# A change to a kernel

A Trainium2 kernel in raw Bass. Each change is traced through the code before it is run; then its result is given, and at the end why.

## The inputs

From the reference program:

~~~python
D_MODEL = 1024
BATCH = 1
SEQ = 1024
DEPTH = 1
ATT_HEADS = 16
ATT_HEAD_DIM = 64
KV_LATENT = 128
IDX_HEADS = 8
IDX_DIM = 64
TOPK_MAX = 256
Q_BLOCK = 128
REL_BUCKETS = 32
REL_MAX_DIST = 128
SSM_INNER = 2 * D_MODEL
SSM_HEAD_DIM = 64
SSM_HEADS = SSM_INNER // SSM_HEAD_DIM
SSM_GROUPS = 4
SSM_HEADS_PER_GROUP = SSM_HEADS // SSM_GROUPS
SSM_STATE = 128
SSM_CONV = 4
SSM_CHUNK = 128
SSM_XBC = SSM_INNER + 2 * SSM_GROUPS * SSM_STATE
FFN_DIM = 2816
FFN_CONV = 3
EPS = 1e-6
IN_SPLITS = (
    ATT_HEADS * ATT_HEAD_DIM,
    KV_LATENT,
    IDX_HEADS * IDX_DIM,
    IDX_DIM,
    IDX_HEADS,
    SSM_INNER,
    SSM_XBC,
    SSM_HEADS,
    D_MODEL,
    D_MODEL,
)
IN_COLS = sum(IN_SPLITS)
MEM_TOKENS = 256
ROPE_THETA = 10000.0
RMS_EPS = 1e-6
NEG_INF = -1e30
MLA_HEADS = 8
Q_LORA = 256
KV_LORA = 128
MLA_NOPE = 64
MLA_ROPE = 32
MLA_QK = MLA_NOPE + MLA_ROPE
MLA_V = 64
MLA_W = MLA_HEADS * MLA_V
DIFF_HEADS = 4
DIFF_D = 32
DIFF_V = 2 * DIFF_D
MEM_HEADS = 4
def setup_inputs(seed=0):
    out = dict(first_inputs(seed))
    for name, value in second_inputs(seed + 1).items():
        if name != "x":
            out[name + "_2"] = value
    return out
def setup_inputs(seed=0):
    import zlib
    import numpy as np
    out = dict(_drawn_inputs(seed))
    spreads = {}
    factors = {'kv_norm': 5.002,
     'conv_ssm_b': 6.474,
     'conv_ffn_b': 7.479,
     'norm_g_2': 8.0,
     'mla_q_norm_g_2': 8.0,
     'mla_kv_norm_g_2': 8.0,
     'mla_qn_g_2': 8.0,
     'mla_kn_g_2': 8.0,
     'diff_qn_g_2': 8.0,
     'diff_kn_g_2': 8.0,
     'diff_lambda_2': 3.97,
     'diff_subln_g_2': 8.0,
     'mem_norm_g_2': 8.0,
     'mem_qn_g_2': 8.0,
     'mem_kn_g_2': 8.0}
    for name, (base, spread) in spreads.items():
        noise = np.random.default_rng([zlib.crc32(name.encode()), seed]).standard_normal(out[name].shape)
        drawn = base * np.exp(spread * noise) if base else spread * noise
        out[name] = __import__('jax').numpy.asarray(drawn.astype(out[name].dtype))
    for name, factor in factors.items():
        out[name] = (out[name] * factor).astype(out[name].dtype)
    return out
~~~

## The kernel

This version passes the check below. Parts that the changes do not touch are left out, as marked.

~~~python
import math
from contextlib import ExitStack
import numpy as np
import concourse.bass as bass
from concourse import mybir
F32 = mybir.dt.float32
BF16 = mybir.dt.bfloat16
I32 = mybir.dt.int32
F32R = mybir.dt.float32r
ALU = mybir.AluOpType
ACT = mybir.ActivationFunctionType
AX = mybir.AxisListType
P = 128
S = 1024
D = 1024
TT = S // P
KT = D // P
# ... lines 18 to 29 left out
XT = (INNER + 2 * GROUPS * 128) // P
# ... lines 31 to 33 left out
MEMT = 256
MLAH, NOPE, ROPE, MQK = 8, 64, 32, 96
DH, DD = 8, 32
MEMH = 4
LAM0 = 0.8 - 0.6 * math.exp(-0.3 * 0)
THETA = 10000.0
BIG = 1e30
# ... lines 41 to 47 stand in the diff
    large = exact + (np.log(np.maximum(n, 1).astype(np.float32) / exact)
                     / math.log(REL_MAX / exact) * (BUCKETS - exact)).astype(np.int32)
# ... lines 50 to 53 left out
def hybrid_two_blocks(nc, t):
    ctx = ExitStack()
    with ctx:
        def sb(name, shape, dt=F32):
            return ctx.enter_context(nc.sbuf_tensor(name, shape, dt))
        def sem(name):
            return ctx.enter_context(nc.semaphore(name))
        arena_at = -(-nc.sbuf_base // 32) * 32
        arena = sb("arena", [P, 49 * Kf])
        rounded_tiles = {}
        def rounded(off):
            if off not in rounded_tiles:
                rounded_tiles[off] = nc.alloc_sbuf_tensor_at(f"rounded{off}", [P, Kf], F32R,
                                                             offset=arena_at + int(off * Kf) * 4)
            return rounded_tiles[off][:, :]
        def at(off, *shape):
            o, n = int(off * Kf), int(np.prod(shape))
            v = arena[:, o:o + n]
            if len(shape) == 2:
                v = v.rearrange("p (a b) -> p a b", b=shape[1])
            if len(shape) == 3:
                v = v.rearrange("p (a b c) -> p a b c", b=shape[1], c=shape[2])
            return v
# ... lines 77 to 79 left out
        after = scan[:, 1, :]
# ... lines 81 to 100 left out
        r_dqn, r_dkn = rows[:, 288:320], rows[:, 320:352]
        sub_gain, head_pair = rows[:, 352:353], rows[:, 354:356]
        r_mqn, r_mkn = rows[:, 416:480], rows[:, 480:544]
        ROWS = [("dt_bias", r_dtb), ("a_log", r_alog), ("d_skip", r_dskip),
                ("mla_qn_g_2", r_qn), ("mla_kn_g_2", r_kn), ("diff_qn_g_2", r_dqn),
# ... lines 106 to 128 left out
        tile_of, before = {}, {}
        ALL, FOR_SCORES, FOR_TURNED, FOR_SUMS = (0, 8), (0, 4), (4, 7), (7, 8)
        def bank(name, n=1, ring=ALL):
            lo, hi = ring
# ... lines 133 to 140 left out
        def psum_of(name):
            b, _, n = tile_of[name]
            return psum[:, b, :] if n == 1 else psum[:, b:b + n, :].rearrange("p a b -> p (a b)")
# ... lines 144 to 149 left out
        def written(name):
            return evacuated[tile_of[name][0]], tile_of[name][1] + 1
# ... lines 152 to 154 left out
        wslot_in = [sem(f"wslot_in{i}") for i in range(W_SLOTS + len(EXTRA_SLOTS))]
# ... lines 156 to 163 left out
        def weight(name, pieces, gate=0, split=False, extra=None):
# ... lines 165 to 174 left out
            order.append((name, i, earlier, [(base[:, 0:f * g].rearrange("p (a b) -> p a b", b=g)[:, :, lo:hi], src)
                                             for f, g, lo, hi, src in pieces], gate))
# ... lines 177 to 186 left out
        def parts_at(name, n):
            i = weights[name][0]
            return [rounded(slot_at(s))[:, 0:(Kf // n) * n].rearrange("p (a b) -> p a b", b=n) for s in (i + 1, i)]
# ... lines 190 to 193 left out
        def w_cols(name, w, k0, kn, lo, n, gate=0, split=False):
            weight(name, [(kn, n, 0, n, w[:, k0:k0 + kn, lo:lo + n])], gate, split)
        def w_wide(name, w, kn, lo, n, gate=0, split=False):
# ... lines 197 to 221 left out
        for half in range(2):
# ... lines 223 to 238 left out
        for c, (lo, n) in enumerate(IN2):
            w_wide(("in2", c), w_in2, 8, lo, n, split=True)
        for j in range(KT):
            w_cols(("z2", j), w_in2, 0, 8, O_Z2 + P * j, P, split=True)
# ... lines 243 to 249 stand in the diff
        consts_in = sem("consts_in")
        rows_in = sem("rows_in")
# ... lines 252 to 256 left out
        relu_used = sem("relu_used")
        exp_ready = sem("exp_ready")
# ... lines 259 to 264 stand in the diff
        hT_out = sem("hT_out")
        attT_out = sem("attT_out")
# ... lines 267 to 287 left out
        parts_made = sem("parts_made")
# ... lines 289 to 330 left out
        hAhi, hAlo = [[rounded(off + k) for k in range(KT)] for off in (16, 0)]
        gate_stage = at(37.5, 2, S)
        dtmp = [at(25 + 0.25 * n, TT * SSMH) for n in range(4)]
        probs1 = [at(off, S) for off in (25, 26, 27, 28, 39.9375)]
        PT_STEP = 384
        pT1 = (22, 36.3125)
        kshi, kslo = [[rounded(16 + 2 * n + m) for n in range(2)] for m in range(2)]
        qstack = [rounded(20 + n) for n in range(2)]
# ... lines 339 to 343 left out
        hBhi, hBlo = [[rounded(off + k) for k in range(KT)] for off in (8, 0)]
# ... lines 345 to 358 left out
        yhi, ylo = [[rounded(off + k) for k in range(2 * KT)] for off in (0, 16)]
        attTd = at(0, KT, S)
        ahi, alo = [[rounded(off + k) for k in range(KT)] for off in (16, 0)]
        mergedT = at(32, KT, S)
        mhi, mlo = [[rounded(off + k) for k in range(KT)] for off in (24, 32)]
# ... lines 364 to 367 left out
        h2hi, h2lo = [[rounded(off + k) for k in range(KT)] for off in (0, 8)]
        accF = [at(38 + n, S) for n in range(2)]
        actT = at(16, FT, S)
        act_parts = [[[rounded(off + n) for n in range(2)] for off in offs]
                     for offs in ((8, 10), (8, 38))]
# ... lines 373 to 376 left out
        h3hi, h3lo = [[rounded(off + k) for k in range(KT)] for off in (0, 16)]
        hs3, junkG = at(38, 2, D), at(24, D)
        pA, pB, zT = at(8, TT, 416), at(24, TT, 1024), at(32, KT, S)
# ... lines 380 to 385 left out
        cqT, ckv2T = at(41, 2, S), at(43, S)
        wuq, wukv = at(44, 2, 768), at(45.5, D)
# ... lines 388 to 398 stand in the diff
            stat_n[name] = len(stat_n) + 1
            stat_at[name] = (col, width)
# ... lines 401 to 452 left out
        for h in range(HEADS):
            for i in range(TT):
                r, j = 64 * (h % 2), h // 2
                units1.append(unit(
                    "a", i, i + 1, qstack[h % 2][:, i * P:(i + 1) * P],
                    lambda lo, hi, h=h: (kshi[h % 2][:, lo:hi], kslo[h % 2][:, lo:hi]),
                    lambda b, j=j: v[:, j, b * P:(b + 1) * P], h=h,
                    mask=strip[:, (7 - i) * P:S] if i < 2 else negmask[:, score_off[i]:score_off[i] + (i + 1) * P]))
        N1, N_MLA = len(units1), MLAH * TT
        subs2 = []
        for h in range(MLAH):
            for i in range(TT):
                subs2.append(unit(
                    "m", i, i + 1, qTm[0:MQK, h, i * P:(i + 1) * P],
                    lambda lo, hi, h=h: kTm[0:MQK, h, lo:hi],
                    lambda b, h=h: vM[:, b, (h // 2) * P:(h // 2 + 1) * P], h=h, mask=strip[:, (7 - i) * P:S]))
# ... lines 469 to 478 stand in the diff
            for i in (3, 7):
                r, j = 64 * (h % 2), h // 2
                subs2.append(unit(
                    "e", i, 2 * 4, [pB[r:r + 64, i - 3 + n, 768 + j * P:768 + (j + 1) * P] for n in range(4)],
                    kmT[r:r + 64, j, :],
                    lambda b, h=h: memkv[:, b, 256 + (h // 2) * P:256 + (h // 2 + 1) * P], h=h, four=len(subs2) % 3))
# ... lines 485 to 498 left out
        STEPS1 = max(summed_at1) + 2
        keys_at1 = {TT * h + 2 * m: (h + 1, m) for h in range(HEADS - 1) for m in range(2)}
# ... lines 501 to 521 stand in the diff
        @block.tensor
        def _(pe):
            def mm(out, lhsT, rhs, start=True, stop=True):
                return pe.matmul(out, lhsT, rhs, start=start, stop=stop)
# ... lines 526 to 528 left out
            def four(name, blocks, ring=ALL):
                out = bank(name, 1, ring)
                pe.wait_ge(*vacated(name))
                for n, src in enumerate(blocks):
                    last = tr(out[:, n * P:(n + 1) * P], src)
                last.then_inc(full(name), 1)
            def stationary_weights(name, wname, xT, half):
# ... lines 536 to 539 left out
                for k in range(KT):
                    last = mm(out, w[:, k, :], xT[:, k, half * 512:half * 512 + 512], k == 0, k == KT - 1)
# ... lines 542 to 544 left out
            def three(out, whigh, wlow, xhigh, xlow, first, last):
                mm(out, whigh, xlow, first, False)
                mm(out, whigh, xhigh, False, False)
                return mm(out, wlow, xhigh, False, last)
# ... lines 549 to 601 left out
            mm(out[0:HEADS, 0:384], relb[0:BUCKETS, :], onehot[0:BUCKETS, :]).then_inc(full("bias"), 1)
# ... lines 603 to 657 left out
            def keys_twice(h, half):
# ... lines 659 to 662 left out
                mm(out, uk_twice[h % 2], ckvT[:, half * 512:half * 512 + 512]).then_inc(full(name), 1)
            for half in range(2):
                keys_twice(0, half)
            for tt in range(TT):
                for half in range(2):
                    out = bank(("v", tt, half))
                    pe.wait_ge(*vacated(("v", tt, half)))
                    mm(out, ckvT[:, tt * P:(tt + 1) * P], uvT[:, half * 512:half * 512 + 512]).then_inc(full(("v", tt, half)), 1)
            for s in range(STEPS1):
# ... lines 672 to 693 left out
                if s in summing_at1:
                    n, b0 = summing_at1[s]
                    u, name = units1[n], sweep_of(units1[n])
                    first = 4 * (u["i"] // 4)
# ... lines 698 to 715 left out
            def ssd_front(c):
# ... lines 717 to 728 left out
                mm(out[:, SSMH:2 * SSMH], ones[:, :], adt[:, c, :]).then_inc(full(("ea", c)), 1)
            def ssd_carry(c, g):
# ... lines 731 to 734 left out
                mm(out, cT[:, g, here], state[:, g * 512:(g + 1) * 512]).then_inc(full(("yo", c, g)), 1)
            def ssd_tail(n):
# ... lines 737 to 744 left out
                if c < TT - 1:
# ... lines 746 to 748 left out
                    mm(out, btok[c % 2][:, g * P:(g + 1) * P], xds[n % 2]).then_inc(full(("st", c, g)), 1)
# ... lines 750 to 790 left out
            def memory():
# ... lines 792 to 798 left out
                for tt in range(2):
                    out = bank(("mem", tt))
                    pe.wait_ge(*vacated(("mem", tt)))
                    for k in range(KT):
                        last = mm(out, memT[:, k, tt * P:(tt + 1) * P], ws[k // 2][:, k % 2, :], k == 0, k == KT - 1)
# ... lines 804 to 831 left out
            four(("kmT",), [memkv[:, n % 2, (n // 2) * P:(n // 2 + 1) * P] for n in range(4)])
# ... lines 833 to 836 left out
            for c, (lo, n) in enumerate(IN2):
                token_rows_parts(("in2", c), n, 8, h3hi, h3lo, "h3" if c == 0 else None)
# ... lines 839 to 845 stand in the diff
            for k in range(3):
                for half in range(2):
                    four(("cqT", k, half), [pA[:, 4 * half + n, k * P:(k + 1) * P] for n in range(4)])
# ... lines 849 to 852 left out
            for tt in range(TT + 2):
                if tt < TT:
# ... lines 855 to 858 left out
                    for lo, hi in chunks(768):
                        for k in range(2):
                            last = mm(out[:, lo:hi], cqT[:, k, here], wuq[:, k, lo:hi], k == 0, k == 1)
# ... lines 862 to 865 left out
                    for lo, hi in chunks(D):
                        last = mm(out[:, lo:hi], ckv2T[:, here], wukv[:, lo:hi])
# ... lines 868 to 877 left out
                            last = tr(out[0:MQK, m * P:(m + 1) * P], src[(tt - 2) % 3][:, h * MQK:(h + 1) * MQK])
                        last.then_inc(full((key, tt - 2, half)), 1)
# ... lines 880 to 885 stand in the diff
                    pe.wait_ge(*vacated(name))
                    pe.wait_ge(*vacated(name, -1))
                    if u["ph"] == "e":
                        for n, q in enumerate(u["q"]):
                            last = mm(out[:, n * MEMT:(n + 1) * MEMT], q, u["k"])
                    else:
                        for lo, hi in chunks(u["nk"] * P):
                            last = mm(out[:, lo:hi], u["q"], u["k"](lo, hi))
                    last.then_inc(full(name), 1)
                if s in turned_at:
                    n = turned_at[s]
                    u = subs2[n]
                    probs = probs2[probs_slot(n)]
                    pe.wait_ge(probs_ready, N1 + blocks2.index(n) + 1)
                    for grp in range(last_group(u) + 1):
                        spots = [2 * m + grp for m in range(4)] if u["ph"] == "e" else range(4 * grp, min(4 * grp + 4, u["nk"]))
                        four(("T", N1 + n, grp), [probs[:, b * P:(b + 1) * P] for b in spots])
                if s in summed_at:
                    n = summed_at[s]
                    u, name = subs2[n], sweep_of(subs2[n])
                    first = 4 * (u["i"] // 4)
# ... lines 907 to 910 left out
                    keys = 2 if u["ph"] == "e" else u["nk"]
                    for b in range(keys):
# ... lines 913 to 930 stand in the diff
        @block.sync
        def _(sp):
# ... lines 933 to 974 left out
            ahead = {"w_uk": relative_bias, ("x", 0): tokens_again, ("so", 0, 1): gate_rows,
                     ("so", 1, 4): branch_inputs, (("o", 1), 0): residual, (("o2", 0), 0): mla_weights}
# ... lines 977 to 987 left out
            for tt in range(TT):
                sp.wait_ge(*written(("o2", 1, tt)))
# ... lines 990 to 992 left out
        def _(pool):
# ... lines 994 to 999 left out
            def split_weights(*names):
                for name in names:
                    n = 416 if name[0] == ("in2", 0) else P
                    raw = weight_at(name, n)
                    high_part, low_part = parts_at(name, n)
                    pool.wait_ge(*loaded(name))
                    pool.tensor_copy(high_part, raw)
# ... lines 1007 to 1012 stand in the diff
            pool.drain()
            pool.affine_select(out=ident[:, :], in_=ident[:, :], compare_op=ALU.not_equal, fill=1.0, base=0,
# ... lines 1015 to 1026 left out
            split_weights(*[("q", j) for j in range(8)])
            split_weights(*[(("z", c), k) for c in range(4) for k in range(0, 8, 2)])
            split_weights(*[("gate", g, j) for g in range(2) for j in range(KT)])
            end_phase(pool)
            pool.wait_ge(phase_done, 4 * 1)
            for h in range(HEADS):
# ... lines 1033 to 1036 left out
                if h in (6, 10, 14):
                    split_weights(("x", h // 4 - 1))
            end_phase(pool)
            split_weights(*[("x", j) for j in range(3, XT)])
# ... lines 1041 to 1066 left out
            split_weights(("so", 0, 0))
            end_phase(pool)
            pool.wait_ge(phase_done, 4 * 4)
            split_weights(*[("so", half, j) for half in range(2) for j in range(KT) if half or j])
            split_weights(*[("ao", j) for j in range(KT)])
            end_phase(pool)
            split_weights(*[(("o", c), k) for c in range(2) for k in range(0, 8, 2)])
            power(*[("h2", i) for i in range(TT)])
            end_phase(pool)
            for j in range(FT):
                split_weights(("up", j, 0), ("up", j, 1))
            end_phase(pool)
            for k in range(0, FT, 2):
                split_weights((("dn", 0), k))
                if k == 8:
                    power(("mem", 0), ("mem", 1))
            for k in range(0, 4, 2):
                split_weights((("dn", 1), k))
            power("memk")
            for k in range(4, FT, 2):
                split_weights((("dn", 1), k))
            split_weights(*[(("in2", 0), k) for k in (0, 2, 4)])
# ... lines 1089 to 1093 left out
            split_weights((("in2", 0), 6))
            split_weights(*[(("in2", 1), k) for k in range(0, 8, 2)])
            power("cc")
            split_weights(*[(("in2", 2), k) for k in range(0, 8, 2)])
            split_weights(*[("z2", j) for j in range(4)])
            power("dd")
            split_weights(*[("z2", j) for j in range(4, KT)])
            power("mqm")
            end_phase(pool)
            for tt in range(TT):
                power(("mq", tt), ("mk", tt))
                pool.drain()
                kh = ktok[tt % 3].rearrange("p (h c) -> p h c", c=MQK)
# ... lines 1107 to 1117 stand in the diff
            def copy(out, name, src=None, func=ACT.Copy, scale=1.0):
                act.wait_ge(*completed(name))
                src = psum_of(name) if src is None else src
                act.activation(out, src, func, scale=scale).then_inc(empty(name), 1)
            def high_part(out, src):
                return act.activation(out, src, ACT.Copy).then_inc(high_made, 1)
            def square_sum(name, src, junk, k=None):
                act.drain()
                ins = act.activation(junk, src, ACT.Square, accum_out=stat_of(name, k))
                return ins
            def scale_tile(name, key, src, buf, tt, first=False):
                if not first and tt >= 2:
# ... lines 1130 to 1132 left out
                act.activation(buf[:, tt % 2, :], src, ACT.Copy, scale=r).then_inc(scaled, 1)
            def index_inputs(half):
                here = slice(half * 512, half * 512 + 512)
                copy(kiT[:, here], ("ki", half))
                for j in range(4):
                    copy(qiT[:, j, here], ("qi", j, half))
# ... lines 1139 to 1153 left out
            for tt in range(TT):
                copy(craw[:, tt, :], ("c", tt), psum_of(("c", tt))[:, 0:168])
            act.wait_ge(mean_ready, stat_n["ckv"])
            n = 0
            for i in range(2, TT):
                for h in range(IDXH):
# ... lines 1160 to 1162 left out
                    copy(rel[:, n % 2, 0:nk], ("ix", i, h), psum_of(("ix", i, h))[:, 0:nk], ACT.Relu)
# ... lines 1164 to 1167 left out
            for half in range(2):
                copy(ckvT[:, half * 512:half * 512 + 512], ("ckvT", half), scale=cols[:, 1, 43:44])
            for key, dst in (("ukT", ukT), ("uvT", uvT)):
                for half in range(2):
                    copy(dst[:, half * 512:half * 512 + 512], (key, half))
            for j in range(8):
                copy(qT[:, j, :], ("q", j), scale=-HD ** -0.5)
            act.wait_ge(bias_out, 16)
            for n in range(4 * TT + 1):
                if n < 4 * TT:
                    if n >= 4:
                        act.wait_ge(z_out[n % 4], 16 * (n // 4))
                    copy(zbuf[:, n % 4, :], ("z", n // TT, n % TT), func=ACT.Silu)
# ... lines 1181 to 1205 left out
            def key_highs(h, half):
                act.wait_ge(*completed(("kk", h, half)))
                act.activation(kshi[h % 2][:, half * 512:half * 512 + 512], psum_of(("kk", h, half)),
                               ACT.Copy).then_inc(key_high[half], 1)
            def query_highs(h):
                r, j = 64 * (h % 2), h // 2
                act.activation(qstack[h % 2][r:r + 64, :], qT[r:r + 64, j, :], ACT.Copy).then_inc(query_high, 1)
# ... lines 1213 to 1215 left out
            for s in range(STEPS1):
# ... lines 1217 to 1225 left out
                if s in turned_at1:
# ... lines 1227 to 1230 left out
                    for grp in range(last_group(u) + 1):
# ... lines 1232 to 1234 left out
                        off = pT1_columns(u, 4 * grp) + (u["i"] % 4) * P / Kf
# ... lines 1236 to 1262 left out
            for n in range(NG + 4):
# ... lines 1264 to 1276 left out
                if 0 <= m < NG:
                    cc, gg = m // GROUPS, m % GROUPS
                    act.wait_ge(gated, m + 1)
                    ins = square_sum(("ssd", cc), yb[cc % 2][:, gg * 512:(gg + 1) * 512], junk, gg)
                    if gg == GROUPS - 1:
                        ins.then_inc(squared, 1)
                if n >= 6 and (n - 6) % GROUPS == 0:
                    cc = (n - 6) // GROUPS
                    act.wait_ge(*rooted(("ssd", cc)))
                    for gg in range(GROUPS):
                        y = yb[cc % 2][:, gg * 512:(gg + 1) * 512]
                        ins = act.activation(y, y, ACT.Copy, scale=stat_of(("ssd", cc), gg))
                    ins.then_inc(ynorm, 1)
                if n >= 7 and (n - 7) % GROUPS == 0:
                    cc = (n - 7) // GROUPS
                    for q in range(4):
                        act.wait_ge(*completed(("yt", cc, q)))
                        src = psum_of(("yt", cc, q))
                        for m in range(4):
                            ins = act.activation(yT[:, 4 * q + m, cc * P:(cc + 1) * P], src[:, m * P:(m + 1) * P], ACT.Copy,
                                                 scale=cols[:, 1, 4 * q + m:4 * q + m + 1])
                        ins.then_inc(empty(("yt", cc, q)), 1)
# ... lines 1299 to 1358 left out
            for k in range(FT):
# ... lines 1360 to 1362 left out
                if k == 1:
                    for tt in range(2):
                        copy(memkv[:, tt, :], ("mem", tt))
# ... lines 1366 to 1377 left out
                if k == 12:
                    act.wait_ge(angle, 1)
                    act.activation(trigT[3], trigT[1], ACT.Sin)
                    act.activation(trigT[4], trigT[1], ACT.Sin, scale=0.5)
                    act.activation(lam[:, 2:4], lam[:, 0:2], ACT.Exp).then_inc(trig, 1)
            copy(kmT.rearrange("p a b -> p (a b)"), ("kmT",))
# ... lines 1384 to 1401 left out
            for c in range(len(IN2)):
                for tt in range(TT):
                    name = ("in2", c, tt)
                    if c == 0:
                        copy(pA[:, tt, :], name, psum_of(name)[:, 0:416])
                    else:
# ... lines 1408 to 1419 stand in the diff
                for half in range(2):
                    dst = cqT[:, k, :] if k < 2 else ckv2T
                    copy(dst[:, half * 512:half * 512 + 512], ("cqT", k, half), scale=cols[:, 1, 40 + k:41 + k])
            for tt in range(TT + 2):
                if tt < TT:
# ... lines 1425 to 1428 left out
                    act.activation(qtok[tt % 3], src, ACT.Copy)
                    act.drain()
                    act.activation(src, src, ACT.Square).then_inc(sq_made, 1)
# ... lines 1432 to 1434 left out
                    act.activation(kh[:, :, 64:96], bc(krot[:, tt, :], MLAH, 1), ACT.Copy)
                    act.wait_ge(*completed(("ukv", tt)))
                    src = psum_of(("ukv", tt)).rearrange("p (h c) -> p h c", c=128)
                    act.activation(kh[:, :, 0:64], src[:, :, 0:64], ACT.Copy)
                    act.activation(vM[:, tt, :].rearrange("p (h c) -> p h c", c=64), src[:, :, 64:128], ACT.Copy)
                    act.drain()
                    act.activation(src[:, :, 0:64], src[:, :, 0:64], ACT.Square).then_inc(sq_made, 1)
                if tt < 2:
                    continue
                for half in range(2):
                    name = ("qTm", tt - 2, half)
                    copy(qTm[0:MQK, 4 * half:4 * half + 4, (tt - 2) * P:(tt - 1) * P], name,
                         psum_of(name)[0:MQK, :].rearrange("p (a b) -> p a b", b=P), scale=head_gain[0:MQK, 0:1])
            end_phase(act)
            act.wait_ge(phase_done, 4 * 9)
            for s in range(STEPS2):
                if s in turned_at:
# ... lines 1452 to 1457 left out
                    for grp in range(last_group(u) + 1):
                        name = ("T", N1 + n, grp)
                        if u["ph"] == "e":
                            copy(pT[:, grp, :], name)
                            continue
                        m = min(4, u["nk"] - 4 * grp)
                        copy(pT[:, 4 * grp:4 * grp + m, here], name,
                             psum_of(name)[:, 0:m * P].rearrange("p (a b) -> p a b", b=P))
                if s < len(subs2):
                    u, g = subs2[s], N1 + s
                    p = probs2[probs_slot(s)][:, 0:u["nk"] * P]
                    if u["ph"] == "e":
# ... lines 1470 to 1473 left out
                        for n in range(4):
                            ins = act.activation(p[:, n * MEMT:(n + 1) * MEMT], psum_of(("S", g))[:, n * MEMT:(n + 1) * MEMT],
                                                 ACT.Exp, scale=-1.0, bias=negmax4[u["four"]][:, n:n + 1],
                                                 accum_out=rsum4[u["four"]][:, n:n + 1])
                        act.drain()
                        act.sem_inc(empty(("S", g)), 1)
                        act.sem_inc(exp_ready, 1)
                    else:
# ... lines 1482 to 1491 stand in the diff
                        act.wait_ge(*written(("PV", "m", MLAH - 1, 1)))
                    else:
                        act.wait_ge(sub_gated, 1)
                    high_part(y2hi[k], zT[:, k, :])
            act.wait_ge(sub_gated, 2)
            high_part(y2hi[5], zT[:, 5, :])
            for k in (6, 7):
                act.wait_ge(*written(("PV", "e", 2 * (k - 6) + 1, 1)))
                high_part(y2hi[k], zT[:, k, :])
# ... lines 1501 to 1504 left out
        def _(dve):
            def tt_(out, a, b, op):
                return dve.tensor_tensor(out=out, in0=a, in1=b, op=op)
# ... lines 1508 to 1521 left out
            def low_part(name, out, src, high_part):
                dve.wait_ge(*high(name))
                return tt_(out, src, high_part.bitcast(F32), ALU.subtract).then_inc(parts_made, 1)
# ... lines 1525 to 1528 left out
            for m, r in enumerate(COL_ROWS):
                ins = dve.tensor_copy(cols[:, m, 0:r], src[:, m * P:m * P + r])
            ins.then_inc(empty("cols"), 1)
# ... lines 1532 to 1588 left out
            dve.tensor_scalar(f3, f2, 1.0, None, ALU.subtract).then_inc(dt_steps, 1)
# ... lines 1590 to 1608 left out
            def key_lows(h, half):
                here = slice(half * 512, half * 512 + 512)
                dve.wait_ge(key_high[half], h + 1)
                tt_(kslo[h % 2][:, here], psum_of(("kk", h, half)), kshi[h % 2][:, here].bitcast(F32),
                    ALU.subtract).then_inc(empty(("kk", h, half)), 1)
            def query_lows(h):
# ... lines 1615 to 1618 left out
                tt_(qstack[h % 2][other:other + 64, :], qT[r:r + 64, j, :], q_high, ALU.subtract).then_inc(stack_ready, 1)
# ... lines 1620 to 1660 left out
            for j in range(XT):
# ... lines 1662 to 1665 left out
                for m in (2, 1, 0):
                    dve.drain()
                    ins = stt(a[:, 3 - m:S], u[:, 0:S - 3 + m], cols[:, 0, m * XT + j:m * XT + j + 1], a[:, 3 - m:S],
                              ALU.mult, ALU.add)
                ins.then_inc(empty(("xc", j)), 1)
# ... lines 1671 to 1782 left out
            for j in range(FT):
                pair = [(actT[:, j, :], ("ug", j), j), (accF[j % 2], ("uv", j), FT + j)]
                for a, name, ch in pair:
                    if name == ("uv", FT - 1):
                        for k in range(2):
                            hi, lo = act_parts[0][k]
                            low_part(("act", 0, k), lo, actT[:, k, :], hi)
# ... lines 1790 to 1795 left out
                    for m in (1, 0):
                        if m == 0:
                            dve.drain()
                        ins = stt(a[:, 2 - m:S], u[:, 0:S - 2 + m], cols[:, 2, 44 * m + ch:44 * m + ch + 1], a[:, 2 - m:S],
                                  ALU.mult, ALU.add)
                    ins.then_inc(empty(name), 1)
# ... lines 1802 to 1804 left out
            for k in range(2, FT):
                hi, lo = act_parts[0][k % 2]
                low_part(("act", 0, k), lo, actT[:, k, :], hi)
# ... lines 1808 to 1815 left out
            for k in range(2):
                hi, lo = act_parts[1][k % 2]
                low_part(("act", 1, k), lo, actT[:, k, :], hi)
# ... lines 1819 to 1831 left out
            for tt in range(2):
                ins = tt_(km[:, tt], km[:, tt], bc(r_mkn, 4, 1), ALU.mult)
            ins.then_inc(sq_ready, 1)
# ... lines 1835 to 1840 stand in the diff
                dve.memset(head_pair[64 * half:64 * half + 64, half:half + 1], 1.0)
            freq = np.power(np.float32(THETA), -np.arange(0, ROPE, 2, dtype=np.float32) / np.float32(ROPE))
# ... lines 1843 to 1852 left out
            dve.tensor_scalar(turns, turns, magic, None, ALU.subtract)
# ... lines 1854 to 1859 left out
            for n in range(2):
                dve.tensor_tensor_reduce(out=dsq[:, 32 * n:32 * n + 32], in0=lamv[:, 2 * n, :], in1=lamv[:, 2 * n + 1, :],
                                         scale=1.0, scalar=0.0, op0=ALU.mult, op1=ALU.add, accum_out=lam[:, n:n + 1])
            dve.drain()
            dve.sem_inc(angle, 1)
            for k in range(2, FT):
                hi, lo = act_parts[1][k % 2]
                low_part(("act", 1, k), lo, actT[:, k, :], hi)
                if k == 18:
# ... lines 1869 to 1871 left out
                    tt_(lam[:, 4:5], lam[:, 3:4], lam[:, 2:3], ALU.subtract)
                    dve.drain()
                    dve.tensor_scalar(cosb, trigT[0], -2.0, 1.0, ALU.mult, ALU.add)
                    dve.tensor_scalar(lam[:, 4:5], lam[:, 4:5], LAM0, None, ALU.subtract)
# ... lines 1876 to 1894 left out
            for tt in range(TT):
                dve.wait_ge(*written(("in2", 0, tt)))
                for k, (lo, hi) in enumerate(((0, 256), (256, 384))):
                    dve.tensor_tensor_reduce(out=dsq[:, lo:hi], in0=pA[:, tt, lo:hi], in1=pA[:, tt, lo:hi], scale=1.0,
# ... lines 1899 to 1965 left out
            for tt in range(TT):
                q = heads(pB[:, tt, 768:1024], 4)
                ins = tt_(q, q, bc(r_mqn, 4, 1), ALU.mult)
            ins.then_inc(heads_ready, 1)
# ... lines 1970 to 2003 left out
            for s in range(STEPS2):
                n = s - 2
                if n in blocks2 and subs2[n]["ph"] == "e":
                    p = probs2[probs_slot(n)].rearrange("p (a b) -> p a b", b=MEMT)
                    r4 = rinv4[subs2[n]["four"]]
                    dve.wait_ge(exp_ready, N1 + n + 1)
                    dve.reciprocal(r4, rsum4[subs2[n]["four"]])
                    dve.drain()
                    tt_(p, p, bc(r4, MEMT), ALU.mult).then_inc(probs_ready, 1)
                elif n in blocks2:
                    u = subs2[n]
                    w = u["nk"] * P
                    p = probs2[probs_slot(n)][:, 0:w]
# ... lines 2017 to 2022 left out
                    else:
                        p0, r0 = probs2[probs_slot(n - 1)][:, 0:w], rinv[:, n % 8 - 1:n % 8]
# ... lines 2025 to 2029 left out
                if s - 1 in summed_at:
# ... lines 2031 to 2036 left out
                    if u["ph"] == "d":
                        dve.tensor_copy(odT[half, h // 2, here], o).then_inc(empty(name), 1)
# ... lines 2039 to 2041 left out
                if s < len(subs2):
# ... lines 2043 to 2046 left out
                    if u["ph"] == "e":
                        dve.tensor_reduce(negmax4[u["four"]], psum_of(name).rearrange("p (a b) -> p a b", b=MEMT),
                                          axis=AX.X, op=ALU.min).then_inc(maximum4, 1)
                    else:
                        if held is not None and not first_map(subs2[held]):
                            dve.wait_ge(*completed(("T", N1 + held, last_group(subs2[held]))))
                        dve.tensor_tensor_reduce(
                            out=probs2[probs_slot(s)][:, 0:w], in0=psum_of(name)[:, 0:w], in1=u["mask"], scale=1.0, scalar=3e38,
                            op0=ALU.add, op1=ALU.min, accum_out=negmax[:, s % 4:s % 4 + 1]).then_inc(empty(name), 1)
                for j in range(2):
                    sums = stat_of(("sub", j))
                    if s == pair_end[j] + 3:
                        dve.wait_ge(*completed(("ss", j)))
                        dve.tensor_copy(sums, psum_of(("ss", j))[:, 0:2 * TT]).then_inc(empty(("ss", j)), 1)
                        dve.drain()
# ... lines 2062 to 2068 stand in the diff
                            name, here = ("sr", j, half), slice(512 * half, 512 * half + 512)
                            dve.wait_ge(*completed(name))
                            stt(odT[:, j, here], psum_of(name), sub_gain, odT[:, j, here],
                                ALU.mult, ALU.mult).then_inc(empty(name), 1)
# ... lines 2073 to 2078 stand in the diff
            for k in (5, 6, 7):
                low_part(("y2", k), y2lo[k], zT[:, k, :], y2hi[k])
            end_phase(dve)
            dve.wait_ge(back_in[3], 16)
            for c in range(2):
                for tt in range(TT):
                    add_to(xo, "o2", c, tt)
# ... lines 2086 to 2102 left out
~~~

## The check

Each version is built for the chip and then run in the instruction-level simulator with its race detector on. The run must end, and the outputs must be finite and agree with the reference within bounds. A version can fail by a data race, a semaphore race, a deadlock, NaN or inf, wrong values, a read of memory that it has not written, or a refusal by the build. The simulator fills memory that was never written with NaN and refuses most reads of bytes that still belong to an earlier tile.

## Change 1, to the kernel above

~~~diff
--- before.py
+++ after.py
@@ -41,7 +41,7 @@
 LOW, TAKEN, SPLIT = -3e38, -3.4e38, -3.2e38
 Kf = 1024
 W_SLOTS = 8
-EXTRA_SLOTS = (12, 13, 14, 15)
+EXTRA_SLOTS = (12, 13)
 def bucket_table():
     n = np.maximum(255 - np.arange(384), 0)
     exact = BUCKETS // 2
@@ -243,7 +243,7 @@
         w_o2 = kp(t["w_out_2"][0])
         for c in range(2):
             for k in range(0, 8, 2):
-                first = c == 0 and k < 4
+                first = c == 0 and k < 2
                 weight((("o2", c), k), [(2, 512, 0, 512, w_o2[:, k:k + 2, 512 * c:512 * c + 512])],
                        ("PV", "m", MLAH - 1, 1) if first else PH_OUT2, True, k if first else None)
         x_in = [sem(f"x_in{i}") for i in range(TT)]
@@ -259,6 +259,9 @@
         probs_ready = sem("probs_ready")
         sub_squared = sem("sub_squared")
         sub_spread = sem("sub_spread")
+        map_high = sem("map_high")
+        map_low = sem("map_low")
+        map_parts = sem("map_parts")
         sub_gated = sem("sub_gated")
         phase_done = sem("phase_done")
         z_out = [sem(f"z_out{i}") for i in range(4)]
@@ -388,11 +391,12 @@
         qtok, ktok = [[at(off, 768) for off in offs] for offs in ((46.5, 48, 8), (47.25, 11.25, 8.75))]
         krot, kr_mean = dtbuf[:, :, 1, :], stat[:, 226:234]
         htmp = at(48.75, 256)
-        probs2 = [at(off, S) for off in (47, 48, 8, 9, 10, 11)] + [at(off, S) for off in range(8)]
+        probs2 = [at(off, S) for off in (47, 48, 8, 9, 10, 11)] + [at(off, S) for off in range(6)]
+        maps = [[rounded(16 + 4 * n + m) for m in range(4)] for n in range(2)]
         pT2 = [at(41, 4, 512), at(43, 8, 512)]
-        odT, odsq, rs_wide = at(16, 2, S), at(18, 2, S), at(20, 2, TT, P)
+        odT, odsq, rs_wide = at(14, 2, S), at(6, S), at(7, TT, P)
         xo = at(24, TT, D)
-        y2hi, y2lo = [[rounded(off) for off in offs] for offs in ((8, 9, 10, 11, 22, 23, 0, 1), range(32, 32 + KT))]
+        y2hi, y2lo = [[rounded(off) for off in offs] for offs in ((8, 9, 10, 11, 47, 48, 0, 1), range(32, 32 + KT))]
         stat_col, stat_n, stat_at = {}, {}, {}
         squared_n = {}
         def chain(name, col, width, by_act=False):
@@ -469,10 +473,9 @@
         for h in range(DH // 2):
             for i in range(TT):
                 for m in (2 * h, 2 * h + 1):
-                    r, j = 32 * (m % 4), m // 4
                     subs2.append(unit(
-                        "d", i, i + 1, pB[r:r + 32, i, j * P:(j + 1) * P],
-                        lambda lo, hi, r=r, j=j: pB[r:r + 32, lo // P:hi // P, 256 + j * P:256 + (j + 1) * P],
+                        "d", i, i + 1, maps[h % 2][m % 2][:, i * P:(i + 1) * P],
+                        lambda lo, hi, h=h, m=m: maps[h % 2][2 + m % 2][:, lo:hi],
                         lambda b, h=h: pB[:, b, 512 + (h // 2) * P:512 + (h // 2 + 1) * P], h=h, m=m,
                         mask=strip[:, (7 - i) * P:S]))
         for h in range(MEMH):
@@ -501,21 +504,27 @@
         queries_at1 = {TT * h + 2: h + 1 for h in range(HEADS - 1)}
         split_at1 = {16 * j + 15 + PV_LAG1 + 13: j for j in range(KT - 1)}
         def probs_slot(n):
-            return n % 6 if n < N_MLA else 6 + (n - N_MLA) % 8
+            return n % 6 if n < N_MLA else 6 + (n - N_MLA) % 6
         def held_by(s):
-            return s - 6 if 6 <= s < N_MLA else s - 8 if s >= N_MLA + 8 else None
+            return s - 6 if 6 <= s < N_MLA or s >= N_MLA + 6 else None
         def sweep_before(n):
             done = [m for m in sweeps2 if m < n and subs2[m]["i"] // 4 == subs2[n]["i"] // 4]
             return sweep_of(subs2[done[-1]]) if done else None
         turned_at = {n + T_LAG: n for n in blocks2}
         summed_at = {n + PV_LAG: n for n in sweeps2}
         STEPS2 = len(subs2) + PV_LAG + 2
+        halved_at = {N_MLA + 16 * (h - 1): h for h in range(DH // 2)}
+        mapped_at = {N_MLA + 16 * (h - 1) + 4 + n: (h, n) for h in range(DH // 2) for n in range(8)}
         pair_end = {j: max(n for n in sweeps2 if subs2[n]["ph"] == "d" and subs2[n]["h"] == 2 * j + 1) + PV_LAG + 1
                     for j in range(2)}
         y2_at = {N_MLA + 12 + 3 * k: k for k in range(4)}
         y2_at[pair_end[0] + 11] = 4
         def last_group(u):
             return (u["nk"] - 1) // 4
+        def map_source(h, side):
+            return pB[:, :, 256 * side + 64 * h:256 * side + 64 * h + 64].rearrange("p t (m c) -> p t m c", c=DD)
+        def map_part(h, side, m, lo, hi):
+            return maps[h % 2][2 * side + m].rearrange("p (t c) -> p t c", c=P)[:, :, lo:hi]
         def end_phase(eng):
             eng.drain()
             eng.sem_inc(phase_done, 1)
@@ -839,7 +848,7 @@
             for j in range(KT):
                 stationary_parts(("z2", j), [("z2", j)], h3hi, h3lo)
             pe.wait_ge(heads_ready, 3)
-            for x in (0, 1, 2, 3, 6, 7):
+            for x in (6, 7):
                 for half in range(2):
                     four(("dT", x, half), [pB[:, 4 * half + n, x * P:(x + 1) * P] for n in range(4)])
             end_phase(pe)
@@ -880,6 +889,9 @@
             end_phase(pe)
             pe.wait_ge(phase_done, 4 * 9)
             for s in range(STEPS2):
+                if s - N_MLA in range(0, 16 * (DH // 2), 16):
+                    for n in range(8):
+                        pe.wait_ge(*written(("map", (s - N_MLA) // 16, n)))
                 if s < len(subs2):
                     u, name = subs2[s], ("S", N1 + s)
                     out = bank(name, 1 if u["nk"] <= 4 else 2)
@@ -913,18 +925,23 @@
                         lo = max(0, b - first) * P if u["ph"] != "e" else 0
                         last = mm(out[:, lo:512], u["v"](b), pT[:, b, lo:512], b == 0, b == keys - 1)
                     last.then_inc(full(name), 1)
+                if s in mapped_at:
+                    h, n = mapped_at[s]
+                    pe.wait_ge(map_parts, h + 1)
+                    x = maps[h % 2][n // 2].bitcast(F32)
+                    four(("map", h, n), [x[:, (4 * (n % 2) + m) * P:(4 * (n % 2) + m + 1) * P] for m in range(4)])
                 for j in range(2):
                     if s == pair_end[j] + 2:
                         pe.wait_ge(sub_squared, j + 1)
                         out = bank(("ss", j))
                         pe.wait_ge(*vacated(("ss", j)))
                         for tt in range(TT):
-                            last = mm(out[:, 2 * tt:2 * tt + 2], odsq[:, j, tt * P:(tt + 1) * P], head_pair)
+                            last = mm(out[:, 2 * tt:2 * tt + 2], odsq[:, tt * P:(tt + 1) * P], head_pair)
                         last.then_inc(full(("ss", j)), 1)
                     if s == pair_end[j] + 8:
                         pe.wait_ge(sub_spread, j + 1)
                         for half in range(2):
-                            four(("sr", j, half), [rs_wide[:, j, 4 * half + n, :] for n in range(4)])
+                            four(("sr", j, half), [rs_wide[:, 4 * half + n, :] for n in range(4)])
             end_phase(pe)
             for c in range(2):
                 token_rows_parts(("o2", c), 512, 8, y2hi, y2lo, "y2" if c == 0 else None)
@@ -1007,6 +1024,13 @@
                     pool.drain()
                     pool.tensor_tensor(out=low_part, in0=raw, in1=high_part.bitcast(F32),
                                        op=ALU.subtract).then_inc(weights_split, 1)
+            def repeat_parts(h):
+                pool.wait_ge(map_low, h + 1)
+                for m in range(2):
+                    pool.tensor_copy(map_part(h, 0, m, 64, P), map_part(h, 0, m, 0, 64))
+                    pool.tensor_copy(map_part(h, 1, m, 32, 64), map_part(h, 1, m, 0, 32))
+                    ins = pool.tensor_copy(map_part(h, 1, m, 96, P), map_part(h, 1, m, 64, 96))
+                ins.then_inc(map_parts, 1)
             for m, value in ((head_gain, 1.0), (ident, 0.0), (tri, 1.0), (after, 1.0), (ones, 1.0), (strip, 0.0), (future, 0.0),
                              (neghalf, -0.5)):
                 pool.memset(m if m is future else m[:, :], value)
@@ -1107,11 +1131,15 @@
                 pool.tensor_tensor(out=kh, in0=kh, in1=bc(stat_of(("mk", tt)), MQK), op=ALU.mult).then_inc(keys_scaled, 1)
             end_phase(pool)
             pool.wait_ge(phase_done, 4 * 9)
-            split_weights(*[(("o2", 0), k) for k in (0, 2)])
+            for h in range(2):
+                repeat_parts(h)
+            split_weights((("o2", 0), 0))
+            for h in range(2, DH // 2):
+                repeat_parts(h)
             power(("sub", 0), ("sub", 1))
             end_phase(pool)
             pool.wait_ge(phase_done, 4 * 10)
-            split_weights(*[(("o2", 0), k) for k in (4, 6)])
+            split_weights(*[(("o2", 0), k) for k in (2, 4, 6)])
             split_weights(*[(("o2", 1), k) for k in range(0, 8, 2)])
         @block.scalar
         def _(act):
@@ -1408,12 +1436,11 @@
                         copy(pB[:, tt, 512 * (c - 1):512 * c], name)
             for j in range(KT):
                 copy(zT[:, j, :], ("z2", j), func=ACT.Silu)
-            for x in (0, 1, 2, 3, 6, 7):
+            for x in (6, 7):
                 for half in range(2):
                     name = ("dT", x, half)
-                    scale = -DD ** -0.5 if x < 2 else 1.0 if x < 4 else -64 ** -0.5
                     copy(pB[:, 4 * half:4 * half + 4, x * P:(x + 1) * P], name,
-                         psum_of(name).rearrange("p (a b) -> p a b", b=P), scale=scale)
+                         psum_of(name).rearrange("p (a b) -> p a b", b=P), scale=-64 ** -0.5)
             end_phase(act)
             act.wait_ge(phase_done, 4 * 8)
             for k in range(3):
@@ -1482,10 +1509,19 @@
                         act.wait_ge(*written(("S", g)))
                         act.activation(p, p, ACT.Exp, scale=-1.0, bias=negmax[:, s % 4:s % 4 + 1],
                                        accum_out=rsum[:, s % 8:s % 8 + 1]).then_inc(exp_ready, 1)
+                if s in halved_at:
+                    h = halved_at[s]
+                    for side in range(2):
+                        for m in range(2):
+                            ins = act.activation(map_part(h, side, m, 0, 32), map_source(h, side)[:, :, m, :], ACT.Copy)
+                    ins.then_inc(map_high, 1)
+                if s - 1 in mapped_at:
+                    h, n = mapped_at[s - 1]
+                    copy(maps[h % 2][n // 2][:, 512 * (n % 2):512 * (n % 2) + 512], ("map", h, n))
                 for j in range(2):
                     if s == pair_end[j] + 1:
                         act.wait_ge(*written(("PV", "d", 2 * j + 1, 1)))
-                        act.activation(odsq[:, j, :], odT[:, j, :], ACT.Square).then_inc(sub_squared, 1)
+                        act.activation(odsq, odT[:, j, :], ACT.Square).then_inc(sub_squared, 1)
                 if s in y2_at:
                     k = y2_at[s]
                     if k < 4:
@@ -1835,6 +1871,7 @@
             dve.wait_ge(pos_in, 96)
             dve.tensor_scalar(head_gain[:, 0:1], head_gain[:, 0:1], -MQK ** -0.5, None, ALU.mult)
             dve.tensor_scalar(sub_gain, sub_gain, 1.0 - LAM0, None, ALU.mult)
+            dve.tensor_scalar(r_dqn, r_dqn, -DD ** -0.5, None, ALU.mult)
             dve.memset(head_pair, 0.0)
             dve.drain()
             for half in range(2):
@@ -2062,7 +2099,7 @@
                         mean(("sub", j), 64)
                     if s == pair_end[j] + 6:
                         dve.wait_ge(*rooted(("sub", j)))
-                        dve.tensor_copy(rs_wide[:, j, :, :].rearrange("p a (h c) -> p (a h) c", c=64),
+                        dve.tensor_copy(rs_wide.rearrange("p a (h c) -> p (a h) c", c=64),
                                         bc(sums, 64)).then_inc(sub_spread, 1)
                     if s == pair_end[j] + 9:
                         for half in range(2):
@@ -2073,6 +2110,14 @@
                             dve.drain()
                             ins = tt_(zT[:, 4 + j, here], zT[:, 4 + j, here], odT[:, j, here], ALU.mult)
                         ins.then_inc(sub_gated, 1)
+                if s - 1 in halved_at:
+                    h = halved_at[s - 1]
+                    dve.wait_ge(map_high, h + 1)
+                    for side, lo in ((0, 32), (1, 64)):
+                        for m in range(2):
+                            ins = tt_(map_part(h, side, m, lo, lo + 32), map_source(h, side)[:, :, m, :],
+                                      map_part(h, side, m, 0, 32).bitcast(F32), ALU.subtract)
+                    ins.then_inc(map_low, 1)
                 if s - 1 in y2_at:
                     k = y2_at[s - 1]
                     low_part(("y2", k), y2lo[k], zT[:, k, :], y2hi[k])
~~~

### Trace

1. The diff, hunk by hunk.
 - `EXTRA_SLOTS` drops 14 and 15; `first` becomes `k < 2`, so (o2,0),2 moves to the ordinary weight slots with gate `PH_OUT2`.
 - Three semaphores: `map_high`, `map_low`, `map_parts`.
 - `probs2` second set shrinks to 0..5. `maps` takes rounded 16..23. `odT` is at 14, `odsq` at 6, `rs_wide` at 7. `y2hi[4]`, `y2hi[5]` move from 22, 23 to 47, 48.
 - "d" units read `maps`; `probs_slot` and `held_by` use 6; `halved_at`, `mapped_at` and the map helpers are new.
 - PE: `dT` only for x = 6, 7; map transposes; waits every 16 steps; indices of `odsq` and `rs_wide`.
 - Pool: `repeat_parts`, new split order. ACT: high halves, map copies, fixed scale. DVE: `r_dqn` scaled, low halves.

2. Is the algebra right? Query columns are high 0:32, low 32:64, and 64:128 repeats 0:64. Key columns are high 0:32, high 32:64, low 64:96, low 96:128. A contraction over 128 gives qh·kh + ql·kh + qh·kl + ql·kl. The factor -DD^-0.5 leaves the `dT` copy and enters `r_dqn`. `map_source` takes 64h..64h+64 per side, which is the old column set for maps 2h and 2h+1. It closes.

3. Are map writes ordered? N_MLA = 64. For h = 0, ACT at s = 48 writes highs and increments `map_high`. DVE at s = 49 waits 1, writes lows and increments `map_low`. Pool waits 1, repeats, increments `map_parts`. PE at 52..59 waits 1 and transposes a half tile; ACT copies it back at 53..60 after `completed`. PE at s = 64 waits `written(("map", 0, n))` for all eight. For the last, h = 3, the high parts come at 96, the transposes at 100..107, the wait at 112. Every producer precedes its reader.

4. Can h = 2 overwrite `maps[0]` while h = 0 reads it? ACT writes at s = 80, after `act.wait_ge(*written(("S", g)))` for unit 80. DVE evacuated S(80) only after PE finished it, and the Trainium skill's TensorE page says matmuls complete in program order, so unit 79 is done. For h = 1 at s = 64, unit 63 is done in the same way. At s = 48 heads 0..5 of the MLA units are done. The places of `qTm` and `kTm` are left out; if one holds 16..23 by head, 16..19 are free at 48 and 20..23 at 64. No fault appears here.

5. Could the new waits lock? Pool runs repeats 0 and 1, then the split of (o2,0),0, then repeat 2. That split needs a load gated on the last MLA PV. PE needs repeat 2 at s = 84. ACT at s = 76 already waits on that PV for `y2_at`, so the PV comes in time in the passing schedule. No cycle.

6. `probs_slot` and `held_by`: unit 70 takes slot 6 + 0, and held is 64, the same slot. For 64..69 held is None, as at first use of the second set before. Six slots served the MLA units with the same lags. The e-branch wait is in lines left out. Closes on the printed lines.

7. Single `odsq` and `rs_wide`: ACT writes `odsq` for j = 1 after waiting for the PV of d head 3, which PE issued long after the ss matmuls of j = 0. DVE writes `rs_wide` for j = 1 after it waited for sr of j = 0. `odT` at 14..15 is first written after the first d PV, behind the MLA PVs on PE; the freed extra slots no longer receive DMA. Closes.

8. Operands: ACT, DVE and Pool write F32R tiles in SBUF, and Pool touches no PSUM. Transposes read `bitcast(F32)`; score matmuls have both sides F32R. DVE inputs all start at partition 0. Legal.

9. `y2hi[4]` at 47 and `y2hi[5]` at 48: who else uses them? `probs2[0]` and `probs2[1]` serve only units below 64, so phase 9 is clear: `y2hi[4]` is written at `pair_end[0] + 11`, and `pT2[1]` ends at 47. What of the weight ring in phase 10? `slot_at` is left out, so its range is derived. In the FFN phase weights stream through it, while `h2hi`, `h2lo` fill 0..15, `actT` at 16 holds FT = 22 tiles up to 38, and `accF` holds 38..39. The arena ends at 49. Eight slots of Kf, which `parts_at` addresses as `rounded(slot_at(s))`, then have only 40..48. Eight of those nine places must include 47 or 48. `probs1` at 39.9375 reaches 40.9375 while the x weights are already being split, which points to 41..48. The phase 8 tiles also begin at 41.

10. Does anything land there while y2 is live? After `phase_done` 4·10, the o2 weights gated by `PH_OUT2` load: (0,2), (0,4), (0,6), (1,0), (1,2), (1,4), (1,6). That is seven weights. `parts_at` names slots i and i+1, so each takes two, 14 slots over a ring of 8. All four pairs are filled, so the pair with 47 or 48 is written by DMA and then by Pool's split. PE's `token_rows_parts(("o2", c), 512, 8, y2hi, y2lo, ...)` reads all eight `y2hi` tiles for both c. The slot bookkeeping in `weight` (`earlier`) tracks earlier weights of the slot, and no printed line makes a load wait for PE's reads of `y2hi`. The old addresses 22, 23 lay outside the ring.

11. Is it a race or only wrong data? The pair belongs to one of the first four ring weights. If it is (0,6) or (1,0), its load is not ordered with PE's reads of `y2hi[4]` or `y2hi[5]` for c = 0: a race. If it is (0,2), the wait for that weight may order the first load before the read, but the later (1,2) load may still meet it. If it is (0,4), the overwriting could be fully ordered, leaving wrong values. Split weights listed before o2 number about 184 pairs, a multiple of 4. With the early unsplit ones unseen, that leans towards (1,0).

12. Weighing: the map pipeline, the probs slots and the relocated sums hold. The fault is `y2hi` placed in the weight ring, reused in phase 10 while the output projection reads it. It rests on the ring's derived range. An unordered access between a weight DMA or Pool's split and PE's read is the likeliest first report, ahead of wrong values.

Verdict before the run: it fails with a data race (chance of passing: 22 in 100).

### Result

The version failed with a data race.

~~~text
RaceCondition: Single-core race (core 0)
READ(rounded47_89) without proper synchronization with prior op WRITE(arena) that updates wslot_in6 to 816, but this READ only waited on wslot_in6 >= 800. The prior op is SDMA packets on HWDGE queue of SP (qSPDynamicHW) engines 0,1,2,3,4,5,6,7,8,9,10,11,12,13,14,15 (#252 on engine 0).
Prior Instruction I-16243 :  SP DMACopy wait:S[phase_done]>=40 out=[dt.float32@arena_set+48128:[[50176, 128], [512, 2], [1, 512]]] in=[dt.float32@in_w_out_2_set+262656:[[1024, 128], [131072, 2], [1, 512]]] queue=qSPDynamicHW mode=Copy oob_is_err=True cce_op=AluOpType.bypass single_packet=False ant_dge_precooked=True  update:S[wslot_in6]+=16
Current Instruction I-15439 :  PE Matmult wait:S[parts_made]>=113 out=[dt.float32@psum_set+1024:[[4096, 128], [1, 512]]] in=[dt.float32r@rounded41_765_set:[[1024, 128], [1, 512]], dt.float32r@rounded47_89_set:[[1024, 128], [1, 128]]] start_tensor_calc=False stop_tensor_calc=False tile_size=(128, 128) tile_position=(0, 0) 
~~~

## Trying a fix

Steps 9 to 11 found it: `wslot_in6` guards place 47 (48128 / 1024), and source offset 262656 identifies `("o2", 1), 2`, whose load overtakes PE's read of `y2hi[4]`. Places 22 and 23 lie outside the ring, but `y2hi[4]` must then wait for `maps[1]` to die.

~~~diff
--- before.py
+++ after.py
@@ -397,5 +397,5 @@
         odT, odsq, rs_wide = at(14, 2, S), at(6, S), at(7, TT, P)
         xo = at(24, TT, D)
-        y2hi, y2lo = [[rounded(off) for off in offs] for offs in ((8, 9, 10, 11, 47, 48, 0, 1), range(32, 32 + KT))]
+        y2hi, y2lo = [[rounded(off) for off in offs] for offs in ((8, 9, 10, 11, 22, 23, 0, 1), range(32, 32 + KT))]
         stat_col, stat_n, stat_at = {}, {}, {}
         squared_n = {}
@@ -519,5 +519,5 @@
                     for j in range(2)}
         y2_at = {N_MLA + 12 + 3 * k: k for k in range(4)}
-        y2_at[pair_end[0] + 11] = 4
+        y2_at[pair_end[1]] = 4
         def last_group(u):
             return (u["nk"] - 1) // 4
~~~

Places 22 and 23 served phase 10 before the change. `pair_end[1]` is 128 + `PV_LAG`; by then ACT has passed its wait for score unit 127, the last reader of `maps[1]`. `sub_gated` reaches 1 earlier, DVE's matching step stays inside `STEPS2`, and the order of the `y2` parts is unchanged, so no new lock appears. The remaining risk is a second fault hidden behind the first, such as the map tiles over the left-out places of `qTm` and `kTm`. Chance of passing: 85 in 100.

The patched version passed the check.

The run confirms that the two restored places and the later step pass together; neither was tested alone, nor was the patched version run on a chip. The patch cures the fault, since no weight slot shares bytes with `y2hi` any more, with the ring taken as places 41..48 (`slot_at` is left out). It gives up the earlier step for `y2hi[4]`; a place in `maps[0]` could likely keep it. The value 128 + `PV_LAG` rests on `sweeps2`, which is left out.

## Why change 1 failed

By the Trainium skill's DMA page, only the full count of a DMA's semaphore shows that its data has landed, and the ring's counts guard weights, not `y2hi`. Before the change the list's places lay outside the slots. A chip is harmed: by the code, the load and split of `(("o2", 0), 2)` likely overwrite places 47 and 48 after `y2hi` is stored there (not run).

The trace in hindsight. Steps 9 and 10 decided it: they derived that the ring includes 47 or 48 and that no printed line makes its loads wait for PE's reads of `y2hi`. Step 9 inferred the ring because `slot_at` is left out; the message confirms 47 as slot 6.

In step 11, "about 184 pairs, a multiple of 4" does not match the printed Pool calls outside o2, which give 8+16+16+24+16+8+8+44+22+12+8 = 182, remainder 2. Its "leans towards (1,0)" is wrong too: the reported load is (1,2), the case it had named under (0,2). The open doubt between a race and wrong values is settled as a race reported first.

To carry over. When a change moves a long-lived tile to a new arena offset, check that offset against the weight ring's slots for every phase until the tile's last read, including loads gated only on the phase in which it is read. Where they overlap, a load that comes after the tile is written must wait for the tile's last read, or the tile must lie outside the slots.
